# A change to a kernel

A Trainium2 kernel in raw Bass. Each change is traced through the code before it is run; then its result is given, and at the end why.

## The inputs

From the reference program:

~~~python
D_MODEL = 1024
BATCH = 1
SEQ = 256
DEPTH = 1
HEAD_DIM = 64
N_HEADS_FOX = 8
N_HEADS_DIL = 8
D_FOX = N_HEADS_FOX * HEAD_DIM
D_DIL = N_HEADS_DIL * HEAD_DIM
D_MIX = D_FOX + D_DIL
D_PROJ = 3 * D_FOX + 3 * D_DIL + N_HEADS_FOX
DIL_PATTERNS = ((128, 1), (512, 4), (2048, 16))
BLOCK = 128
ROPE_THETA = 10000.0
N_GROUPS = 4
EXPERTS_PER_GROUP = 8
N_EXPERTS = N_GROUPS * EXPERTS_PER_GROUP
TOP_K_INNER = 2
D_EXPERT = 512
EPS = 1e-6
NEG = -1e30
FORGET_BIAS_INIT = 3.0
DEPTH_2 = 2
GRID_W = 64
CTX_LEN = 256
N_DIFF_HEADS = 6
DIFF_HEAD_DIM = 64
DIFF_V_DIM = 2 * DIFF_HEAD_DIM
N_FOURIER_GROUPS = 4
FOURIER_GROUP_DIM = 64
ATTN_QK_W = N_DIFF_HEADS * 2 * DIFF_HEAD_DIM
ATTN_V_W = N_DIFF_HEADS * DIFF_V_DIM
FOURIER_W = N_FOURIER_GROUPS * FOURIER_GROUP_DIM
EVEN_IN_W = 2 * ATTN_QK_W + ATTN_V_W + FOURIER_W
EVEN_MIX_W = ATTN_V_W + FOURIER_W
CONV_K = 3
N_EXPERTS_2 = 16
EC_CAPACITY_FACTOR = 2
D_EXPERT_2 = 1024
ROPE_BASE = 10000.0
Q_BLOCK = 128
N_ODD = DEPTH_2 // 2
def setup_inputs(seed=0):
    out = dict(first_inputs(seed))
    for name, value in second_inputs(seed + 1).items():
        if name != "x":
            out[name + "_2"] = value
    return out
def setup_inputs(seed=0):
    import zlib
    import numpy as np
    out = dict(_drawn_inputs(seed))
    spreads = {}
    factors = {'q_norm_fox': 4.823,
     'k_norm_fox': 3.163,
     'q_norm_dil': 2.936,
     'k_norm_dil': 3.381,
     'out_norm_fox': 2.724,
     'out_norm_dil': 3.616,
     'b_router_group': 8.0,
     'b_router_expert': 4.656,
     'norm_mix_2': 5.848,
     'norm_ffn_2': 6.842,
     'attn_q_norm_2': 8.0,
     'attn_k_norm_2': 8.0,
     'lam_q1_2': 3.204,
     'lam_k1_2': 3.01,
     'lam_q2_2': 4.155,
     'lam_k2_2': 3.607,
     'attn_subln_2': 8.0}
    for name, (base, spread) in spreads.items():
        noise = np.random.default_rng([zlib.crc32(name.encode()), seed]).standard_normal(out[name].shape)
        drawn = base * np.exp(spread * noise) if base else spread * noise
        out[name] = __import__('jax').numpy.asarray(drawn.astype(out[name].dtype))
    for name, factor in factors.items():
        out[name] = (out[name] * factor).astype(out[name].dtype)
    return out
~~~

## The kernel

This version passes the check below. Parts that the changes do not touch are left out, as marked.

~~~python
from contextlib import ExitStack
import numpy as np
import concourse.bass as bass
from concourse import mybir
F32 = mybir.dt.float32
I32 = mybir.dt.int32
ALU = mybir.AluOpType
ACT = mybir.ActivationFunctionType
AX = mybir.AxisListType
P = 128
S = 256
T = S // P
D = 1024
KD = D // P
NC = 512
HD = 64
EPS = 1e-6
NEG = -1e30
SLOTS = 6
C = 32
E1, E2 = 32, 16
GE = 4
G1 = 4
PC = 7
ARENA = 12288
HEAD = 8192
UPPER = 4096
# ... lines 28 to 34 stand in the diff
class Mixture:
    def __init__(self, steps, ne, nf, nd, arrived, done, first, done0, k0, scale, shift, gate, fresh, stage):
        self.stage, self.lent = stage, LENT[stage]
        self.guests = GUESTS if stage == 1 else {}
# ... lines 39 to 45 left out
def rope_tables(ang, half):
    sign = np.where((np.arange(HD) // half) % 2 == 0, -1.0, 1.0)
    return np.cos(ang), np.sin(ang) * sign
def constants():
    p = np.arange(P)
    blocks = lambda a: a.reshape(T, P, -1).transpose(1, 0, 2).reshape(P, -1)
    q, k = np.arange(S)[:, None], np.arange(S)[None, :]
    d = q - k
    causal = np.where(d >= 0, 0.0, NEG)
    count = sum(((d >= 0) & (d % r == 0) & (d // r <= P)).astype(np.float64) for r in (1, 4, 16))
    dilated = np.where(count > 0, np.log(np.maximum(count, 1.0)), NEG)
    pos = np.arange(S, dtype=np.float32)
    inv = (1.0 / (np.float32(10000.0) ** (np.arange(0, HD, 2, dtype=np.float32) / np.float32(HD)))).astype(np.float32)
    a1 = pos[:, None] * inv[None, :]
    cos1, sin1 = rope_tables(np.concatenate([a1, a1], 1), HD // 2)
    nf = HD // 4
    inv2 = (np.float32(10000.0) ** (-np.arange(nf, dtype=np.float32) / np.float32(nf))).astype(np.float32)
    ar = np.floor(pos / HD).astype(np.float32)[:, None] * inv2
    ac = (pos % HD).astype(np.float32)[:, None] * inv2
    cos2, sin2 = rope_tables(np.concatenate([ar, ar, ac, ac], 1), nf)
    ws = 2 * np.pi * ((np.arange(S)[:, None] * np.arange(S)) % S) / S
    wd = 2 * np.pi * ((np.arange(HD)[:, None] * np.arange(HD)) % HD) / HD
    two = np.eye(2)
# ... lines 69 to 75 stand in the diff
        "chan": np.concatenate([np.kron(two, np.cos(wd)), np.kron(two, np.sin(wd))], 1),
        "dftc": blocks(np.cos(ws) / np.sqrt(S * HD)), "dfts": blocks(-np.sin(ws) / np.sqrt(S * HD)),
    }
    at, cols = {}, 0
    for name, a in parts.items():
        at[name] = (cols, a.shape[1])
        cols += a.shape[1]
    return at, np.concatenate([a.astype(np.float32) for a in parts.values()], 1)
CONST_AT, CONST = constants()
COLS = ["norm_mix", "norm_ffn", "out_norm", "norm_mix0", "norm_mix1", "norm_ffn0", "norm_ffn1", "subln", "c", "c_ctx",
        "b00", "b01", "b03", "b04", "b10", "b11", "b13", "b14", "conv0", "conv1", "conv2", "b_forget"]
ROWS = ["q_fox", "k_fox", "q_dil", "k_dil", "q_att", "k_att", "lam_q1", "lam_k1", "lam_q2", "lam_k2", "b_router"]
ROW_W = [HD] * 10 + [G1 + E1]
ROW_AT = dict(zip(ROWS, np.cumsum([0] + ROW_W[:-1]).tolist()))
# ... lines 90 to 99 left out
    items, at = [], {}
# ... lines 101 to 104 left out
        at[stage, n] = len(items)
# ... lines 106 to 112 left out
    after = [[], [(0, 0)], [], [(0, 1)], [(1, 0), (1, 1)], [(3, 0), (3, 1)]]
# ... lines 114 to 126 left out
    after = [[], [(2, 0)], [(2, 1), (4, 0)], [(4, 1)], [(5, 0), (5, 1)], [(6, 0), (6, 1), (7, 0), (7, 1)]]
# ... lines 128 to 135 left out
    after = [[(8, 0), (8, 1)], [(9, 0)], [(9, 1), (10, 0)], [(10, 1), (11, 0), (11, 1)], [], []]
# ... lines 137 to 146 left out
def transformer_blocks(nc, x, ctx_in, w_in, w_out, w_gate, w_up, w_down, ada_w, ada_b, attn_w_in, attn_w_out,
                       conv_w_in, conv_w_out, moe_w_gate, moe_w_up, moe_w_down, router, const_in, cols_in, rows_in, out):
    items, ITEM = plan_items()
    stack = ExitStack()
    with stack:
        def sb(name, shape, dt=F32):
            return stack.enter_context(nc.sbuf_tensor(name, shape, dt))
        def sem(name):
            return stack.enter_context(nc.semaphore(name))
        bank = [stack.enter_context(nc.psum_tensor(f"bank{i}", [P, NC], F32)) for i in range(8)]
        ring_all = sb("ring", [P, SLOTS, KD, NC])
        ring = [ring_all[:, i, :, :] for i in range(SLOTS)]
        n_const = CONST.shape[1]
        room = sb("room", [P, n_const + D + sum(ROW_W)])
        cb, ada_acc, rows = room[:, 0:n_const], room[:, n_const:n_const + D], room[:, n_const + D:]
        cols = sb("cols", [P, len(COLS), KD])
        router_sb = sb("router_sb", [P, KD, G1 + E1 + 2 * E2 + 8])
        low = sb("low", [P, 2 * T * D])
        xn = low[:, 0:T * D].rearrange("p (t d) -> p t d", d=D)
        hT = low[:, T * D:].rearrange("p (k s) -> p k s", s=S)
        h = sb("h", [P, T, D])
        gate_rows = sb("gate_rows", [P, 2, 2, D])
        gate_strips = sb("gate_strips", [P, QW])
# ... lines 170 to 178 stand in the diff
        arena_at = [0]
        def carve(*shape, at=None):
            n = int(np.prod(shape))
            if at is not None:
# ... lines 183 to 191 left out
        def const(name):
            a, n = CONST_AT[name]
            return cb[:, a:a + n]
        def row(name, n=HD):
            return rows[:, ROW_AT[name]:ROW_AT[name] + n]
        def col(name):
            return cols[:, COLS.index(name), :]
        ident = const("ident")
# ... lines 200 to 226 left out
        first_loaded, const_loaded, ctx_loaded, half_loaded = (sem(n + "_loaded") for n in ("first", "const", "ctx", "half"))
# ... lines 228 to 230 left out
        def dve_step(ins):
            chain_at["dve"] += 1
            ins.then_inc(dve_chain, 1)
            nc.vector.wait_ge(dve_chain, chain_at["dve"])
# ... lines 235 to 258 left out
        def norm_act(j, src, i, ready):
# ... lines 260 to 264 left out
            nc.scalar.activation(dst[:, 0, :], src[:, 0, :], ACT.Square, scale=float(D) ** -0.5, accum_out=ss[:, 0:1]).then_inc(sq_done[0], 1)
# ... lines 266 to 269 left out
        def norm_dve(j, src, i, ready):
# ... lines 271 to 275 left out
            nc.vector.tensor_tensor_reduce(out=dst[:, 1, :], in0=src[:, 1, :], in1=src[:, 1, :], scale=1.0 / D, scalar=EPS,
                                           op0=ALU.mult, op1=ALU.add, accum_out=ss[:, 1:2]).then_inc(sq_done[1], 1)
# ... lines 278 to 292 left out
        def keep_pe(n, b=0):
            for _ in range(n):
                nc.tensor.matmul(IDLE[b][:, 0:P], some, some, start=True, stop=True)
# ... lines 296 to 312 left out
        def tr_act(i, t, dst, scale, shift, banks=TR):
            nc.scalar.wait_ge(tr_done, 4 * i + 2 * t + 1)
            for k in range(4):
                bias = zero_col[:, 0:1] if shift is None else shift[:, k:k + 1]
# ... lines 317 to 319 left out
        def tr_dve(i, t, dst, scale, shift, banks=TR):
            nc.vector.wait_ge(tr_done, 4 * i + 2 * t + 2)
            for k in range(4, KD):
                bias = zero_col[:, 0:1] if shift is None else shift[:, k:k + 1]
# ... lines 324 to 369 left out
                    last = nc.tensor.matmul(banks[0][32 * j:32 * j + 32, 0:QW], const("ones")[:, 0:C], acc[:, j * QW:(j + 1) * QW],
                                            start=True, stop=True)
            elif sec % 6 == G_M:
                for n in range(2):
                    last = nc.tensor.matmul(banks[n][:, :], const("ones"), acc[:, n * NC:(n + 1) * NC], start=True, stop=True)
# ... lines 375 to 378 left out
        def ada_use_dve(j, banks):
# ... lines 380 to 387 left out
            if sec == G_M:
# ... lines 389 to 391 left out
                dve.tensor_tensor(g[:, NC:D], g[:, NC:D], banks[1][:, :], ALU.add).then_inc(ada_used, 1)
# ... lines 393 to 404 left out
        def heads(name, units, sq, qn, tmp, first_ready, banks):
# ... lines 406 to 479 left out
            def gain_dve(u):
# ... lines 481 to 489 left out
                dve.tensor_tensor(view(qn[:, q % 2, 0:n]), view(banks[u % NB][:, 0:n]),
                                  r8.unsqueeze(2).broadcast_to([P, nh, HD]), ALU.mult).then_inc(qns, 1)
# ... lines 492 to 499 left out
                if un["rope"]:
                    dve.wait_ge(qgs, q + 1)
                    dve.tensor_tensor(view(qn[:, q % 2, 0:n]), view(sq[:, q % 2, 0:n]),
                                      un["rope"][0].unsqueeze(1).broadcast_to([P, nh, HD]), ALU.mult).then_inc(cosd, 1)
            def rot_pool(u):
# ... lines 505 to 508 left out
                _, sin, half = un["rope"]
# ... lines 510 to 601 left out
        sp_pr_pt = carve(6 * S)
# ... lines 603 to 636 left out
        def lambda_act():
            nc.scalar.wait_ge(lam_steps, 1)
            nc.scalar.activation(small[:, 12:14], small[:, 12:14], ACT.Exp).then_inc(lam_steps, 1)
# ... lines 640 to 653 left out
        def forget_sum_pe():
            nc.tensor.wait_ge(forget_steps, FG_COPIED)
            nc.tensor.matmul(FG, const("stack")[:, C - 8:C], fs, start=True, stop=True).then_inc(forget_steps, 1)
# ... lines 657 to 660 left out
        def forget_act():
            nc.scalar.wait_ge(forget_steps, FG_Z)
            nc.scalar.activation(fa[0:8, :], fa[0:8, :], ACT.Exp, scale=-1.0).then_inc(forget_steps, 1)
            nc.scalar.wait_ge(forget_steps, FG_EXP)
            nc.scalar.activation(fa[0:8, :], fa[0:8, :], ACT.Ln, bias=const("ones")[0:8, 0:1]).then_inc(forget_steps, 1)
# ... lines 666 to 686 left out
        def bias_dve(n):
            nc.vector.wait_ge(cb_mm, n + 1)
            for t in range(T):
                w = P * (t + 1)
                nc.vector.tensor_tensor((bias1 if t else bias0)[:, 2 * n:2 * n + 2, :],
                                        TR[n % 2][:, :].rearrange("p (h k) -> p h k", k=S)[:, :, 0:w],
                                        const(f"causal{t}").unsqueeze(1).broadcast_to([P, 2, w]), ALU.add).then_inc(cb_done, 1)
# ... lines 694 to 711 left out
        def max_dve(u):
# ... lines 713 to 720 left out
            bias = const(f"dilated{t}") if br else (bias1 if t else bias0)[:, hd, :]
            nc.vector.tensor_tensor_reduce(out=sp[:, u % 2, 0:w], in0=bank[2 + u % 2][:, 0:w], in1=bias, scale=-1.0, scalar=3e38,
                                           op0=ALU.add, op1=ALU.min, accum_out=negm[:, u:u + 1]).then_inc(at_m, 1)
        def exp_act(u):
# ... lines 725 to 729 left out
            nc.scalar.activation(pr[:, u % 2, 0:w], sp[:, u % 2, 0:w], ACT.Exp, bias=negm[:, u:u + 1], scale=-1.0,
                                 accum_out=lsum[:, u:u + 1]).then_inc(at_e, 1)
# ... lines 732 to 760 left out
        def out1_dve(g):
            dve = nc.vector
            t, br, _ = att1[8 * g]
            rl = small[:, 96:104]
            dve.wait_ge(at_v, 8 * (g + 1))
            dve.wait_ge(at_e, 8 * (g + 1))
            dve_step(nc.vector.reciprocal(rl, lsum[:, 8 * g:8 * g + 8]))
            nc.vector.tensor_tensor(h[:, t, br * NC:(br + 1) * NC].rearrange("p (h d) -> p h d", d=HD),
                                    bank[5][:, :].rearrange("p (h d) -> p h d", d=HD),
                                    rl.unsqueeze(2).broadcast_to([P, 8, HD]), ALU.mult).then_inc(at_o, 1)
        def out1_act(g):
            t, br, _ = att1[8 * g]
# ... lines 773 to 775 left out
            nc.scalar.activation(sq_junk[:, :], h[:, t, br * NC:(br + 1) * NC], ACT.Square,
                                 accum_out=small[:, 104 + g:105 + g]).then_inc(at_q, 1)
        out1_root = {}
        def out1_sum_dve(g):
            nc.vector.wait_ge(at_q, g + 1)
            sums_added(small[:, 104 + g:105 + g], NC)
            out1_root[g] = chain_at["sums"]
        def out1_norm_dve(g):
            t, br, _ = att1[8 * g]
            sl = h[:, t, br * NC:(br + 1) * NC]
            nc.vector.wait_ge(roots_done, out1_root[g])
            nc.vector.tensor_scalar(sl, sl, small[:, 108 + g:109 + g], float(NC) ** 0.5, ALU.mult, ALU.mult).then_inc(at_n, 1)
        def out1_pool(g):
# ... lines 789 to 805 stand in the diff
            return bank[4 if g == 3 and k >= 2 else 7][:, k * P:(k + 1) * P]
        def turn_out1_pe(g):
            pe = nc.tensor
            t, br, _ = att1[8 * g]
# ... lines 810 to 815 left out
            for k in range(4):
                last = nc.tensor.transpose(turned_out1(g, k), h[:, t, br * NC + k * P:br * NC + (k + 1) * P], ident)
            last.then_inc(on_tr, 1)
        def put_out1_act(g):
            t, br, _ = att1[8 * g]
            nc.scalar.wait_ge(on_tr, g + 1)
            for k in range(2 if g == 3 else 4):
                last = nc.scalar.activation(hT[:, 4 * br + k, t * P:(t + 1) * P], turned_out1(g, k), ACT.Identity,
                                            bias=zero_col[:, 0:1], scale=on_cols[:, 4 * br + k:4 * br + k + 1])
            last.then_inc(on_act, 1)
        def put_out1_dve(g):
            if g < 3:
                return
            t, br, _ = att1[8 * g]
# ... lines 830 to 895 left out
        def unit_gain_dve(n):
# ... lines 897 to 903 left out
            v.tensor_tensor(per_head(csq), per_head(ck[n]), row("k_att").unsqueeze(1).broadcast_to([P, 8, HD]), ALU.mult).then_inc(cu_gained, 1)
# ... lines 905 to 914 left out
        def ctx_load_act():
# ... lines 916 to 920 left out
            nc.scalar.dma_start(rows[:, c:c + 2 * HD], rows_in[:, c:c + 2 * HD].broadcast_to([P, 2 * HD])).then_inc(ctx_loaded, 16)
        def ctx_square_act():
            nc.scalar.wait_ge(ctx_loaded, 64)
            for t in range(T):
                nc.scalar.activation(ctx_junk, ctx_rows[t], ACT.Square, scale=float(D) ** -0.5, accum_out=ctx_ss[:, t:t + 1]).then_inc(ctx_sq, 1)
# ... lines 926 to 937 left out
        def ctx_turn_pe(t, e):
# ... lines 939 to 941 left out
            for b in range(2):
                for k in range(4 * b, 4 * b + 4):
                    last = nc.tensor.transpose(CT[b][:, (k % 4) * P:(k % 4 + 1) * P], ctx_rows[t][:, k::KD], ident)
                last.then_inc(ctx_tr, 1)
        def ctx_put_act(t):
# ... lines 947 to 949 left out
            for k in range(4):
                last = nc.scalar.activation(ctxT[:, k, t * P:(t + 1) * P], CT[0][:, k * P:(k + 1) * P], ACT.Identity,
                                            bias=mod_ctx[:, 0, k:k + 1], scale=mod_ctx[:, 1, k:k + 1])
# ... lines 953 to 964 left out
        def attend1(s):
# ... lines 966 to 970 left out
                yield "values", s - 3
            g, at = divmod(s - 10, 8)
            if g >= 0 and at < 3:
# ... lines 974 to 981 stand in the diff
            yield "proj", (0, 0, 4)
            yield "proj", (1, 0, 4)
            for u in range(6):
                yield "proj", (u, 4 if u < 2 else 0, KD)
                yield "sum", u
                if u:
                    yield "ada_add", 1
# ... lines 989 to 992 left out
                yield "ada_add", ADDS_EARLY[u] - (1 if u else 0)
                if u >= 2:
                    yield "tr", u - 2
            for u in range(6, 12):
# ... lines 997 to 1005 left out
                yield "ada_add", 2 if u < 8 else 1
                if u == 11:
                    yield "bias", 0
                    yield "bias", 1
                yield "proj", (u, 3, 6)
                yield from attend1(s + 1)
                yield "ada_add", 1 if u < 10 else 2
                if u > 6:
                    yield "tr", u - 1
                if u == 11:
                    yield "bias", 2
                    yield "bias", 3
# ... lines 1018 to 1020 left out
                yield "ada_add", 1
# ... lines 1022 to 1025 left out
            yield "out_norm", 3
            yield "turn_out", 3
            yield "out_mm", (0, 1, 0)
        def block1_pe():
# ... lines 1030 to 1039 stand in the diff
                elif what == "forget":
                    if i == 0:
                        forget_strips_pe()
                    elif i == 1:
# ... lines 1044 to 1053 left out
                elif what == "bias":
# ... lines 1055 to 1068 left out
        def load_gate_act(l):
            nc.scalar.dma_start(gate_rows[:, 1, 0, :], ada_b[l:l + 1, G_M * D:(G_M + 1) * D].broadcast_to([P, D])).then_inc(gate_loaded[l][0], 16)
        def load_strips_act(l):
            for j in range(4):
                at = G_F * D + j * QW
# ... lines 1074 to 1085 stand in the diff
                nc.scalar.activation(condT[:, :, c], col(name), ACT.Silu).then_inc(cond_done, 1)
            act.wait_ge(const_loaded, 48)
            lambda_act()
            for what, i in steps1():
# ... lines 1090 to 1103 left out
                    copy_act(i)
                elif what == "out":
                    out1_act(i)
                elif what == "turn_out":
# ... lines 1108 to 1114 stand in the diff
            for name in ("k_fox", "k_dil"):
                dve_step(nc.vector.tensor_scalar(row(name), row(name), float(HD) ** 0.5, None, ALU.mult))
            lambda_dve()
            w1 = router_sb[:, :, 0:G1 + E1]
            dve_step(nc.vector.tensor_tensor(w1, w1, col("norm_ffn").unsqueeze(2).broadcast_to([P, KD, G1 + E1]), ALU.mult))
            for what, i in steps1():
# ... lines 1121 to 1133 left out
                elif what == "ada_add":
# ... lines 1135 to 1137 left out
                elif what == "bias":
# ... lines 1139 to 1163 left out
        act_s = carve(KD, C)
        z_s = carve(QW)
        scaled = carve(T, GE * C)
        wselT = carve(2, S)
        assert arena_at[0] <= UPPER
        r_temps = [carve(T, E1, at=UPPER - 2 * S + n * T * E1) for n in range(6)]
        logits = carve(T, G1 + E1)
# ... lines 1171 to 1174 left out
        rankm, comb = (room[:, spare + n * T * E1:spare + (n + 1) * T * E1].rearrange("p (t e) -> p t e", e=E1) for n in range(2))
        assert spare + 2 * T * E1 <= n_const + D + ROW_AT["b_router"]
# ... lines 1177 to 1180 left out
        lg_mm, rt_act, rt_dve, rk_mm = sem("logits_mm"), sem("route_act"), sem("route_dve"), sem("rank_mm")
# ... lines 1182 to 1187 left out
        LG = [bank[1], bank[0]]
        shift_row = router_sb[:, 0, E2:2 * E2]
        def logits_pe(m, c0, n, banks):
            pe, i = nc.tensor, 2 * m + 1
# ... lines 1192 to 1199 stand in the diff
                    nc.tensor.matmul(LG[0][:, P:P + n], const("ones"), shift_row, start=True, stop=True)
                for k in range(KD):
                    last = nc.tensor.matmul(LG[t][:, 0:n], hT[:, k, t * P:(t + 1) * P], router_sb[:, k, c0:c0 + n],
                                            start=(k == 0), stop=(k == KD - 1))
                last.then_inc(lg_mm, 1)
# ... lines 1205 to 1212 stand in the diff
                nc.vector.wait_ge(norm_roots[t], 2 * m + 2)
                ins = nc.vector.scalar_tensor_tensor(logits[:, t, 0:n], LG[t][:, 0:n], rs[:, t:t + 1], extra, ALU.mult, ALU.add)
                dve_step(ins)
        def router_dve(l):
            v = nc.vector
            w = router_sb[:, :, G1 + E1 + l * E2:G1 + E1 + (l + 1) * E2]
            spent = router_sb[:, :, 0:E2]
            v.wait_ge(ada_used, job_at[6 * l + SC_F, 0] + 1)
            dve_step(v.tensor_tensor(spent, w, mod[:, l, 2, :].unsqueeze(2).broadcast_to([P, KD, E2]), ALU.mult))
            dve_step(v.tensor_reduce(shift_row, spent.rearrange("p k e -> p e k"), AX.X, ALU.add))
# ... lines 1223 to 1286 stand in the diff
        aff = r_temps[0][:, :, 0:E2]
        workT, maskT, slotT = (xgT[0:E2, 2 * n:2 * n + 2, :].rearrange("p a b -> p (a b)") for n in range(3))
# ... lines 1289 to 1332 stand in the diff
        y_closed = sem("y_closed")
        GU = [bank[0], bank[1]]
        SUMS, WT = bank[2], bank[3]
        XG = [bank[0], bank[1], bank[2], bank[3]]
# ... lines 1337 to 1354 left out
        for stage in (2, 3):
            at = ITEM["moe", stage - 1]
            for i in range(6 * E2):
# ... lines 1358 to 1394 left out
        def gather_act(M, k, g, r):
            for kk in range(0, KD, 2):
                nc.scalar.wait_ge(M.gathered, nth_group(M, KD * g + kk + 1, KD, r, k))
                bias = zero_col[:, 0:1] if M.shift is None else M.shift[:, kk:kk + 1]
                nc.scalar.activation(xgT[:, gathered_at(M, g) + kk, :], XG[kk % 4][:, 0:GE * C], ACT.Identity, bias=bias,
                                     scale=M.scale[:, kk:kk + 1]).then_inc(M.xg_act, 1)
        def gather_dve(M, k, g, r):
            v = nc.vector
            for kk in range(1, KD, 2):
                v.wait_ge(M.gathered, nth_group(M, KD * g + kk + 1, KD, r, k))
                bias = zero_col[:, 0:1] if M.shift is None else M.shift[:, kk:kk + 1]
                v.tensor_scalar(xgT[:, gathered_at(M, g) + kk, :], XG[kk % 4][:, 0:GE * C], M.scale[:, kk:kk + 1], bias,
                                ALU.mult, ALU.add).then_inc(M.xg_dve, 1)
        def select_dve(M, k, g, r, looped):
# ... lines 1409 to 1420 left out
            iota = const("iota").unsqueeze(1).unsqueeze(1).broadcast_to([P, T, GE, C])
            rank = rank.unsqueeze(3).broadcast_to([P, T, GE, C])
            v.tensor_tensor(four(scaled[:, :, :]), iota, rank, ALU.is_equal).then_inc(M.sel, 1)
            v.wait_ge(M.sel, nth_group(M, 2 * g + 1, 2, r, k))
            v.tensor_tensor(scaled[:, :, :], scaled[:, :, :], rs.unsqueeze(2).broadcast_to([P, T, GE * C]), ALU.mult).then_inc(M.sel, 1)
            v.tensor_tensor(four(wsel[:, b, :]), iota, rank, ALU.is_equal).then_inc(M.wsel, 1)
# ... lines 1427 to 1500 left out
        def down_pe(M, k, e, r):
# ... lines 1502 to 1506 left out
            for part in range(M.nd):
# ... lines 1508 to 1510 left out
                w = wait_moe_item(pe, M, i, r, k).rearrange("p (k n) -> p k n", n=D)
# ... lines 1512 to 1529 left out
        def back_pe(M, k, e, r):
# ... lines 1531 to 1533 left out
            for n, order in enumerate((((0, 0), (0, 2), (1, 1), (1, 3)), ((0, 1), (0, 3), (1, 0), (1, 2)))):
                if n:
                    pe.wait_ge(M.y, nth(M, 8 * e + 4, 8, r, k))
                for t, j in order:
                    rows_, at = slice(32 * j, 32 * j + 32), (j % 2) * QW
                    nc.tensor.matmul(Y[2 * t + j // 2][:, at:at + QW], wselT[rows_, e % 2, t * P:(t + 1) * P], z_s[rows_, :],
                                     start=(n == 0 and e == 0 and M.fresh), stop=(n == 1 and e == M.ne - 1 and M.gate is not None)).then_inc(M.y, 1)
# ... lines 1541 to 1574 left out
        def turn_act_dve(M, k, e, r):
            nc.vector.wait_ge(M.act, nth(M, e + 1, 1, r, k))
            nc.vector.transpose(act_s[:, 0:M.w // C, :].rearrange("p k c -> p (k c)"), silu_s[:, 0:M.w]).then_inc(M.a_turned, 1)
# ... lines 1578 to 1698 left out
        def pass_pool(M, k):
# ... lines 1700 to 1702 left out
            with pool.Fori(0, LOOPS) as r:
                for g in (2, 3):
# ... lines 1705 to 1708 left out
                    nc.gpsimd.tensor_copy(cm_g[:, b, :], comb[:, :, bass.ds(at, GE)]).then_inc(M.staged, 1)
        def load_expert(M, k, e, r, looped, src, free):
            def put(i, rows_):
# ... lines 1712 to 1714 left out
                if i in M.lent:
                    n = M.lent[i]
                    nc.sync.dma_start(lent[n].rearrange("p (k n) -> p k n", n=rows_.shape[2]), rows_).then_inc(lent_arrived[n], 16)
                    return
                slot = ring_place(M, i) % SLOTS
                nc.sync.dma_start(ring[slot][:, :, :].rearrange("p a b -> p (a b)").rearrange("p (k n) -> p k n", n=rows_.shape[2]),
                                  rows_).then_inc(M.arrived[slot], 16)
            def put_pair(i, rows_):
# ... lines 1723 to 1725 left out
                slots = ring_all[:, at % SLOTS:at % SLOTS + 2, :, :].rearrange("p s a b -> p (s a b)")
                nc.sync.dma_start(slots.rearrange("p (k n) -> p k n", n=rows_.shape[2]), rows_).then_inc(arrived[at % SLOTS], 16)
# ... lines 1728 to 1777 left out
        MX = Mixture(kind1, E1, 1, 1, [sem(f"more_arrived{i}") for i in range(SLOTS)], sem("more_item_done"), 0, 0, 1, col("norm_ffn"), None,
# ... lines 1779 to 1783 left out
        def more_passes(eng, passes, hint, one_pass, at_end=None):
            name = f"more_passes_{eng.engine.name}"
            eng.br_lt(passes, 1, on_true=name + "_none", on_false=name).branch_hint(hint)
            with nc.body(name, valid_engines=[eng.engine]):
                with eng.Fori(0, passes) as p:
                    one_pass(p)
                if at_end:
                    eng.wait_ge(MX.done, (passes * (MX.per * E1)))
# ... lines 1792 to 1794 left out
        def more_dve(p):
            nc.vector.tensor_scalar(rankm[:, :, :], rankm[:, :, :], -float(C), None, ALU.add).then_inc(shifted, 1)
# ... lines 1797 to 1928 left out
        def max2_dve(u):
            for m in range(2):
                w = 2 * u + m
                nc.vector.wait_ge(a2_s, w + 1)
                nc.vector.tensor_reduce(negm2[:, w:w + 1], bank[2 + m][:, :], AX.X, ALU.max, negate=True).then_inc(a2_m, 1)
        def exp2_act(u):
            for m in range(2):
# ... lines 1936 to 1939 left out
                nc.scalar.activation(pr2[w % 4], bank[2 + m][:, :], ACT.Exp, bias=negm2[:, w:w + 1],
                                     accum_out=lsum2[:, w:w + 1]).then_inc(a2_e, 1)
# ... lines 1942 to 1995 left out
        def out2_sum_dve(g):
            v = nc.vector
            _, nh = out2_rows(g)
# ... lines 1999 to 2009 left out
        def out2_norm_dve(g):
# ... lines 2011 to 2013 left out
            nc.vector.tensor_tensor(o, o, small[:, 216:216 + nh].unsqueeze(2).broadcast_to([P, nh, DV]), ALU.mult).then_inc(a2_o, 1)
# ... lines 2015 to 2338 left out
        def _(sp):
            for t in range(T):
                sp.dma_start(xn[:, t, :], x[0, t * P:(t + 1) * P, :]).then_inc(rows_moved[t], 16)
            sp.dma_start(cols[:, :, :], cols_in.rearrange("p (n k) -> p n k", k=KD)).then_inc(first_loaded, 16)
            sp.dma_start(ident, const_in[:, 0:P]).then_inc(first_loaded, 16)
            for half, landed in enumerate((half_loaded, arrived[0])):
                of = slice(4 * half, 4 * half + 4)
                first = w_in[0][:, items[0][1]:items[0][1] + NC].rearrange("(p k) n -> p k n", p=P)
                sp.dma_start(ring[0][:, of, :], first[:, of, :]).then_inc(landed, 16)
            sp.dma_start(router_sb[:, :, :], router.rearrange("(p k) n -> p k n", k=KD)).then_inc(const_loaded, 16)
            sp.dma_start(rows[:, :], rows_in.broadcast_to([P, sum(ROW_W)])).then_inc(const_loaded, 16)
# ... lines 2350 to 2362 left out
                sp.wait_ge(M2[1].y_added, 4 + 2 * (t + 1))
                sp.dma_start(out[0, t * P:(t + 1) * P, :], xn[:, t, :]).then_inc(rows_moved[t], 16)
            for t in range(T):
                sp.wait_ge(rows_moved[t], 32)
# ... lines 2367 to 2373 stand in the diff
            pass_pool(M1, 0)
            ctx_root_pool()
            for n in range(T):
# ... lines 2377 to 2383 left out
        def _(act):
# ... lines 2385 to 2402 left out
        def _(dve):
# ... lines 2404 to 2424 left out
        def _(pe):
# ... lines 2426 to 2478 left out
~~~

## The check

Each version is built for the chip and then run in the instruction-level simulator with its race detector on. The run must end, and the outputs must be finite and agree with the reference within bounds. A version can fail by a data race, a semaphore race, a deadlock, NaN or inf, wrong values, a read of memory that it has not written, or a refusal by the build. The simulator fills memory that was never written with NaN and refuses most reads of bytes that still belong to an earlier tile. The race detector takes semaphore waits and drains, with what follows from them, as order. Queue order serves between TensorE's matmuls and transposes, except in the row-tile case below; on another engine it does not order a compute instruction's write after an earlier compute instruction's read, whatever the distance. It also counts as data races, when nothing orders them, two engines on one PSUM bank and 32-partition quadrant, reads included; two matmuls from different row tiles of one tiling mode into one bank and quadrant; and two Pool instructions in which different Q7 cores both read or both write the same 16 partitions, the cores being counted from each operand's start partition. A wait on an engine's compute instruction covers its earlier compute instructions. Most reads of SBUF or PSUM bytes last written under another tensor's name are refused, padding included.

## Change 1, to the kernel above

~~~diff
--- before.py
+++ after.py
@@ -28,7 +28,7 @@
 QW = D // 4
 LENT = {0: {}, 1: {4: "room", 5: "arena", 6: "upper", 9: "gate_rows", 10: "low"},
         2: {4: "arena", 5: "upper", 6: "room", 9: "gate_rows", 10: "low"}, 3: {4: "upper", 5: "arena", 6: "room", 9: "gate_rows", 10: "low"}}
-FILL = (20, 5, 5, 25, 9, 22, 12, 7, 4, 9, 4)
+FILL = (8, 5, 5, 25, 25, 22, 12, 7, 4, 9)
 CTX_LOAD, CTX_TURN, UNITS, UNIT_TURN = 20, {21: 0, 22: 1}, {24: 0, 28: 1}, {25: 0, 26: 1}
 PAIRED = (4, 14)
 LAM_INIT = 0.8 - 0.6
@@ -69,7 +69,7 @@
     parts = {
         "ident": np.eye(P), "before": p[:, None] < p[None, :], "ones": np.ones((P, P)),
         "stack": p[:, None] % C == np.arange(C)[None, :],
-        "iota": np.repeat(np.arange(C)[None, :], P, 0),
+        "iota": np.repeat(1 + np.arange(C)[None, :], P, 0),
         "causal0": causal[:P, :P], "causal1": causal[P:, :],
         "dilated0": dilated[:P, :P], "dilated1": dilated[P:, :],
         "cos1": blocks(cos1), "sin1": blocks(sin1), "cos2": blocks(cos2), "sin2": blocks(sin2),
@@ -170,9 +170,8 @@
         mod = sb("mod", [P, 2, 4, KD])
         mod_ctx = sb("mod_ctx", [P, 2, KD])
         condT = sb("condT", [P, KD, 2])
-        columns = sb("columns", [P, 9 + KD + 1 + 1])
+        columns = sb("columns", [P, 9 + KD + 1])
         zero_col, minus_half, on_cols = columns[:, 0:1], columns[:, 1:9], columns[:, 9:10 + KD]
-        one_cell = columns[0:1, 10 + KD:11 + KD]
         small = sb("small", [P, 224])
         flag = sb("flag", [P, 1], I32)
         arena = sb("arena", [P, ARENA])
@@ -789,17 +788,20 @@
             root_pool(small[:, 108 + g:109 + g], small[:, 104 + g:105 + g])
         on_tr, on_act, on_dve = sem("on_tr"), sem("on_act"), sem("on_dve")
         on_steps = sem("on_loaded_and_turned")
-        on_row = sp_pr_pt[0:1, 0:D + P]
+        on_rows = sp_pr_pt[0:KD + 1, 0:P]
         sub_col = on_cols[:, KD:KD + 1]
+        def gain_rows_load_act():
+            a = COLS.index("out_norm") * KD
+            nc.scalar.dma_start(on_rows[0:KD, :].rearrange("k (q a) -> k q a", a=KD),
+                                cols_in[:, a:a + KD].rearrange("(k q) a -> k q a", k=KD)).then_inc(on_steps, 16)
+            a = COLS.index("subln") * KD
+            nc.scalar.dma_start(on_rows[KD:KD + 1, :].rearrange("k (q a) -> k q a", a=KD),
+                                cols_in[0:P // KD, a:a + KD].unsqueeze(0)).then_inc(on_steps, 16)
         def gain_cols_pe():
-            nc.tensor.wait_ge(on_steps, 16)
-            for k in range(KD + 1):
-                if k == KD:
-                    nc.tensor.wait_ge(first_loaded, 48)
-                last = nc.tensor.matmul(bank[3][:, k:k + 1], on_row[:, k * P:(k + 1) * P], one_cell, start=True, stop=True)
-            last.then_inc(on_steps, 1)
+            nc.tensor.wait_ge(on_steps, 32)
+            nc.tensor.matmul(bank[3][:, 0:KD + 1], on_rows, ident[0:KD + 1, 0:KD + 1], start=True, stop=True).then_inc(on_steps, 1)
         def gain_cols_dve():
-            nc.vector.wait_ge(on_steps, 17)
+            nc.vector.wait_ge(on_steps, 33)
             dve_step(nc.vector.tensor_copy(on_cols[:, :], bank[3][:, 0:KD + 1]))
             nc.vector.tensor_scalar(sub_col, sub_col, (1.0 - LAM_INIT) * float(2 * HD) ** 0.5, None, ALU.mult)
         def turned_out1(g, k):
@@ -974,8 +976,9 @@
                 yield ("out", "out_sum", "out_norm")[at], g
             for step in AFTER1.get(s, ()):
                 yield step
-            if 18 <= s < 24:
-                yield "ada_add", 1
+            if s in ADDS_LATE:
+                yield "ada_add", ADDS_LATE[s]
+        ADDS_LATE = {18: 1, 19: 3, 20: 2}
         ADDS_EARLY = (1, 2, 2, 2, 3, 2)
         def steps1():
             yield "strips", 0
@@ -1030,10 +1033,9 @@
             pe = nc.tensor
             pe.wait_ge(setup_done, 1)
             keep_pe(FILL[4])
-            gain_cols_pe()
-            keep_pe(FILL[10])
             tr_pe(0, 0, xn_ready(0, 0), AB)
             tr_pe(0, 1, xn_ready(0, 1), own=True)
+            gain_cols_pe()
             for what, i in steps1():
                 if what == "proj":
                     h1["proj_pe"](*i)
@@ -1074,12 +1076,9 @@
                 nc.scalar.dma_start(gate_strips[32 * j:32 * j + 32, :], ada_b[l:l + 1, at:at + QW].broadcast_to([C, QW])).then_inc(gate_loaded[l][1], 16)
         def block1_act():
             act = nc.scalar
-            a = COLS.index("out_norm") * KD
-            act.dma_start(on_row[:, 0:D].rearrange("o (p k) -> o p k", k=KD), cols_in[:, a:a + KD].unsqueeze(0)).then_inc(on_steps, 16)
-            a = COLS.index("subln") * KD
-            act.dma_start(on_row[:, D:D + P].rearrange("o (p k) -> o p k", k=KD), cols_in[0:P // KD, a:a + KD].unsqueeze(0)).then_inc(first_loaded, 16)
+            gain_rows_load_act()
             norm_act(0, xn, 0, [(rows_moved[0], 16)])
-            act.wait_ge(first_loaded, 48)
+            act.wait_ge(first_loaded, 32)
             tr_act(0, 0, hT, col("norm_mix"), None, AB)
             tr_act(0, 1, hT, col("norm_mix"), None)
             for c, name in enumerate(("c", "c_ctx")):
@@ -1108,7 +1107,7 @@
                     put_out1_act(i)
         def block1_dve():
             norm_dve(0, xn, 0, [(rows_moved[1], 16)])
-            nc.vector.wait_ge(first_loaded, 48)
+            nc.vector.wait_ge(first_loaded, 32)
             tr_dve(0, 0, hT, col("norm_mix"), None, AB)
             tr_dve(0, 1, hT, col("norm_mix"), None)
             nc.vector.wait_ge(const_loaded, 48)
@@ -1192,8 +1191,7 @@
             for t in range(T):
                 if t:
                     tr_pe(i, t, out_ready(m, t), banks)
-                    if m == 1:
-                        keep_pe(FILL[7])
+                    keep_pe(FILL[7])
                 for s_, v in hT_ready(i, t):
                     pe.wait_ge(s_, v)
                 if m and t == 0:
@@ -1205,8 +1203,8 @@
         def logits_act(i, banks):
             for t in range(T):
                 raw_act(i, t, banks)
-        def logits_dve(m, n, extra):
-            for t in range(T):
+        def logits_dve(m, n, extra, only=None):
+            for t in range(T) if only is None else (only,):
                 nc.vector.wait_ge(lg_mm, 2 * m + t + 1)
                 if m and t == 0:
                     dve_step(nc.vector.tensor_copy(extra, LG[0][:, P:P + n]))
@@ -1223,64 +1221,66 @@
             dve_step(v.tensor_tensor(w, w, mod[:, l, 3, :].unsqueeze(2).broadcast_to([P, KD, E2]), ALU.mult))
         def bc(a, *shape):
             return a.broadcast_to([P, *shape])
-        def first_max_dve(z, iota, n, best, eq, idx):
+        TAKEN, UNLIKE = 1e30, 2e30
+        eq_g, pen_g, zg = r_temps[0][:, :, 0:G1], r_temps[0][:, :, G1:2 * G1], r_temps[0][:, :, 2 * G1:3 * G1]
+        first8, pair8 = r_temps[4][:, :, 0:8], r_temps[4][:, :, 8:16]
+        zrest, zexp, zsel, taken = r_temps[1], r_temps[2], r_temps[3], r_temps[5]
+        gmax, gidx, gsum, nbest, esum, gtop = (small[:, 120 + 2 * n:122 + 2 * n] for n in range(6))
+        def route1_tile_dve(t):
             v = nc.vector
-            dve_step(v.tensor_reduce(best, z, AX.X, ALU.max))
-            dve_step(v.tensor_tensor(eq, z, bc(best.unsqueeze(2), T, n), ALU.is_equal))
-            dve_step(v.scalar_tensor_tensor(eq, eq, -64.0, bc(iota.unsqueeze(1), T, n), ALU.mult, ALU.add))
-            dve_step(v.tensor_reduce(idx, eq, AX.X, ALU.min))
-            dve_step(v.tensor_tensor(eq, eq, bc(idx.unsqueeze(2), T, n), ALU.is_equal))
-        one_g, one_a, one_b = r_temps[0][:, :, 0:G1], r_temps[1], r_temps[2]
-        zsel, zg, taken = r_temps[3], r_temps[4][:, :, 0:G1], r_temps[5][:, :, :]
-        gmax, gidx, gsum, best1, best2, eidx, ediff, gtop = (small[:, 120 + 2 * n:122 + 2 * n] for n in range(8))
-        gpen = r_temps[4][:, :, 8:8 + G1]
+            z, of = logits[:, t, 0:G1], slice(t, t + 1)
+            logits_dve(0, G1 + E1, row("b_router", G1 + E1), t)
+            v.tensor_reduce(gmax[:, of], z, AX.X, ALU.max, negate=True).then_inc(rt_dve, 1)
+            v.wait_ge(rt_dve, 3 * t + 1)
+            dve_step(v.tensor_scalar(eq_g[:, t, :], z, gmax[:, of], 0.0, ALU.add, ALU.is_equal))
+            dve_step(v.scalar_tensor_tensor(eq_g[:, t, :], eq_g[:, t, :], -64.0, const("iota")[:, 0:G1], ALU.mult, ALU.add))
+            dve_step(v.tensor_reduce(gidx[:, of], eq_g[:, t, :], AX.X, ALU.min))
+            dve_step(v.tensor_scalar(pen_g[:, t, :], eq_g[:, t, :], gidx[:, of], NEG, ALU.not_equal, ALU.mult))
+            dve_step(v.tensor_tensor(zsel[:, t, :].rearrange("p (g e) -> p g e", g=G1), logits[:, t, G1:].rearrange("p (g e) -> p g e", g=G1),
+                                     pen_g[:, t, :].unsqueeze(2).broadcast_to([P, G1, E1 // G1]), ALU.add))
+            dve_step(v.max(first8[:, t, :], zsel[:, t, :]))
+            v.tensor_scalar(nbest[:, of], first8[:, t, 0:1], -1.0, None, ALU.mult).then_inc(rt_dve, 1)
+            dve_step(v.tensor_copy(pair8[:, t, 0:2], first8[:, t, 0:2]))
+            dve_step(v.match_replace(zrest[:, t, :], pair8[:, t, :], zsel[:, t, :], TAKEN))
+            v.tensor_scalar(taken[:, t, :], zrest[:, t, :], TAKEN, None, ALU.is_equal).then_inc(rt_dve, 1)
         def route1_dve():
             v = nc.vector
-            logits_dve(0, G1 + E1, row("b_router", G1 + E1))
-            iota = const("iota")
-            first_max_dve(logits[:, :, 0:G1], iota[:, 0:G1], G1, gmax, one_g, gidx)
-            v.tensor_tensor(zg, logits[:, :, 0:G1], bc(gmax.unsqueeze(2), T, G1), ALU.subtract).then_inc(rt_dve, 1)
-            dve_step(v.tensor_scalar(gpen, one_g, -NEG, NEG, ALU.mult, ALU.add))
-            dve_step(v.tensor_tensor(zsel[:, :, :].rearrange("p t (g e) -> p t g e", g=G1),
-                                     logits[:, :, G1:].rearrange("p t (g e) -> p t g e", g=G1),
-                                     gpen.unsqueeze(3).broadcast_to([P, T, G1, E1 // G1]), ALU.add))
-            first_max_dve(zsel[:, :, :], iota, E1, best1, one_a[:, :, :], eidx)
-            dve_step(v.scalar_tensor_tensor(zsel[:, :, :], one_a[:, :, :], 2 * NEG, zsel[:, :, :], ALU.mult, ALU.add))
-            first_max_dve(zsel[:, :, :], iota, E1, best2, one_b[:, :, :], eidx)
-            v.tensor_tensor(taken, one_a[:, :, :], one_b[:, :, :], ALU.add).then_inc(rt_dve, 1)
-            v.tensor_tensor(ediff, best2, best1, ALU.subtract).then_inc(rt_dve, 1)
-            v.wait_ge(rt_act, 2)
-            dve_step(v.tensor_reduce(gsum, zg, AX.X, ALU.add))
-            dve_step(v.scalar_tensor_tensor(gsum, ediff, 1.0, gsum, ALU.add, ALU.mult))
-            dve_step(v.reciprocal(gtop, gsum))
-            dve_step(v.tensor_tensor(ediff, ediff, gtop, ALU.mult))
-            dve_step(v.tensor_tensor(comb[:, :, :], one_a[:, :, :], bc(gtop.unsqueeze(2), T, E1), ALU.mult))
-            dve_step(v.tensor_tensor(zsel[:, :, :], one_b[:, :, :], bc(ediff.unsqueeze(2), T, E1), ALU.mult))
-            dve_step(v.tensor_tensor(comb[:, :, :], comb[:, :, :], zsel[:, :, :], ALU.add))
+            dve_step(v.memset(pair8, UNLIKE))
+            for t in range(T):
+                route1_tile_dve(t)
+            v.wait_ge(rt_dve, 6)
+            v.wait_ge(rt_act, 4)
+            dve_step(v.tensor_tensor(comb[:, :, :], taken[:, :, :], zexp[:, :, :], ALU.mult))
+            dve_step(v.tensor_reduce(esum, comb[:, :, :], AX.X, ALU.add))
+            dve_step(v.tensor_tensor(esum, esum, gsum, ALU.mult))
+            dve_step(v.reciprocal(gtop, esum))
+            dve_step(v.tensor_tensor(comb[:, :, :], comb[:, :, :], bc(gtop.unsqueeze(2), T, E1), ALU.mult))
             v.wait_ge(rk_mm, 1)
-            dve_step(v.tensor_tensor(zsel[:, :, :], bank[1][:, 0:T * E1].rearrange("p (t e) -> p t e", t=T), taken, ALU.mult))
-            dve_step(v.scalar_tensor_tensor(rankm[:, :, :], zsel[:, :, :], -1.0, taken, ALU.add, ALU.add))
             v.tensor_reduce(small[:, 140:141], bank[1][:, T * E1:(T + 1) * E1], AX.X, ALU.max).then_inc(rt_dve, 1)
+            dve_step(v.scalar_tensor_tensor(rankm[:, :, :], bank[1][:, 0:T * E1].rearrange("p (t e) -> p t e", t=T), 1.0, taken[:, :, :],
+                                            ALU.add, ALU.mult))
         def flag_dve():
             v = nc.vector
             iota = const("iota")
-            v.wait_ge(rt_dve, 4)
-            dve_step(v.tensor_scalar(small[:, 144:144 + PC], iota[:, 1:1 + PC], float(C), small[:, 140:141], ALU.mult, ALU.is_lt))
+            v.wait_ge(rt_dve, 7)
+            dve_step(v.tensor_scalar(small[:, 144:144 + PC], iota[:, 0:PC], float(C), small[:, 140:141], ALU.mult, ALU.is_lt))
             dve_step(v.tensor_reduce(small[:, 141:142], small[:, 144:144 + PC], AX.X, ALU.add))
             v.tensor_copy(flag[:, :], small[:, 141:142]).then_inc(flag_done, 1)
         def route1_act():
-            nc.scalar.wait_ge(rt_dve, 1)
-            nc.scalar.activation(zg, zg, ACT.Exp).then_inc(rt_act, 1)
-            nc.scalar.wait_ge(rt_dve, 3)
-            nc.scalar.activation(ediff, ediff, ACT.Exp).then_inc(rt_act, 1)
+            for t in range(T):
+                nc.scalar.wait_ge(rt_dve, 3 * t + 1)
+                nc.scalar.activation(zg[:, t, :], logits[:, t, 0:G1], ACT.Exp, bias=gmax[:, t:t + 1], accum_out=gsum[:, t:t + 1]).then_inc(rt_act, 1)
+                nc.scalar.wait_ge(rt_dve, 3 * t + 2)
+                nc.scalar.activation(zexp[:, t, :], zsel[:, t, :], ACT.Exp, bias=nbest[:, t:t + 1]).then_inc(rt_act, 1)
         def rank_pe():
-            keep_pe(FILL[0])
-            nc.tensor.wait_ge(rt_dve, 2)
             R = bank[1]
+            nc.tensor.wait_ge(rt_dve, 3)
             nc.tensor.matmul(R[:, 0:E1], const("before"), taken[:, 0, :], start=True, stop=True)
             nc.tensor.matmul(R[:, E1:2 * E1], const("ones"), taken[:, 0, :], start=True, stop=False)
+            nc.tensor.matmul(R[:, 2 * E1:3 * E1], const("ones"), taken[:, 0, :], start=True, stop=False)
+            keep_pe(FILL[0])
+            nc.tensor.wait_ge(rt_dve, 6)
             nc.tensor.matmul(R[:, E1:2 * E1], const("before"), taken[:, 1, :], start=False, stop=True)
-            nc.tensor.matmul(R[:, 2 * E1:3 * E1], const("ones"), taken[:, 0, :], start=True, stop=False)
             nc.tensor.matmul(R[:, 2 * E1:3 * E1], const("ones"), taken[:, 1, :], start=False, stop=True).then_inc(rk_mm, 1)
             keep_pe(FILL[1])
         CAP = 2 * S // E2
@@ -1289,44 +1289,49 @@
         best8 = xgT[0:E2, 6, 0:8]
         onesT = xgT[0:E2, 8:10, :].rearrange("p a b -> p (a b)")
         aff_steps = sem("aff_steps")
-        AF_Z, AF_EXP, AF_COMB, AF_TURNED, AF_SLOT, AF_BACK = range(1, 7)
+        AF_Z, AF_EXP, AF_COMB, AF_TURNED, AF_MASK, _, AF_BOTH, AF_BACK = range(1, 9)
         def route2_dve(l):
             v = nc.vector
             logits_dve(1 + l, E2, router_sb[:, 1, E2:2 * E2])
             z = logits[:, :, 0:E2]
             dve_step(v.tensor_reduce(gmax, z, AX.X, ALU.max))
             v.tensor_tensor(aff, z, bc(gmax.unsqueeze(2), T, E2), ALU.subtract).then_inc(aff_steps, 1)
-            v.wait_ge(aff_steps, 6 * l + AF_EXP)
+            v.wait_ge(aff_steps, 8 * l + AF_EXP)
             dve_step(v.tensor_reduce(gsum, aff, AX.X, ALU.add))
             dve_step(v.reciprocal(gtop, gsum))
             v.tensor_tensor(comb[:, :, 0:E2], aff, bc(gtop.unsqueeze(2), T, E2), ALU.mult).then_inc(aff_steps, 1)
             dve_step(v.memset(onesT, 1.0))
-            v.wait_ge(aff_steps, 6 * l + AF_TURNED)
+            v.wait_ge(aff_steps, 8 * l + AF_TURNED)
             left = bank[1][0:E2, 0:S]
             for n in range(CAP // 8):
                 dve_step(v.max(best8, left))
                 dve_step(v.match_replace(workT, best8, left, -1.0))
                 left = workT
-            dve_step(v.tensor_scalar(maskT, workT, 0.0, None, ALU.is_lt))
-            dve_step(v.tensor_tensor_scan(slotT, onesT, maskT, 0.0, ALU.mult, ALU.add))
-            v.tensor_tensor(slotT, slotT, maskT, ALU.mult).then_inc(aff_steps, 1)
-            v.wait_ge(aff_steps, 6 * l + AF_BACK)
-            dve_step(v.tensor_scalar(rankm[:, :, 0:E2], bank[2][:, 0:T * E2].rearrange("p (t e) -> p t e", t=T), -1.0, None, ALU.add))
+            v.tensor_scalar(maskT, workT, 0.0, None, ALU.is_lt).then_inc(aff_steps, 1)
+            v.wait_ge(aff_steps, 8 * l + AF_MASK)
+            v.tensor_tensor_scan(slotT, onesT, maskT, 0.0, ALU.mult, ALU.add).then_inc(aff_steps, 1)
+            slots, chosen = (bank[2][:, n * T * E2:(n + 1) * T * E2].rearrange("p (t e) -> p t e", t=T) for n in range(2))
+            v.wait_ge(aff_steps, 8 * l + AF_BOTH)
+            dve_step(v.tensor_copy(rankm[:, :, 0:E2], chosen))
+            v.wait_ge(aff_steps, 8 * l + AF_BACK)
+            dve_step(v.tensor_tensor(rankm[:, :, 0:E2], slots, rankm[:, :, 0:E2], ALU.mult))
         def route2_act(l):
-            nc.scalar.wait_ge(aff_steps, 6 * l + AF_Z)
+            nc.scalar.wait_ge(aff_steps, 8 * l + AF_Z)
             nc.scalar.activation(aff, aff, ACT.Exp).then_inc(aff_steps, 1)
         def route2_pe(l):
             pe = nc.tensor
             keep_pe(FILL[2], 1)
-            pe.wait_ge(aff_steps, 6 * l + AF_COMB)
+            pe.wait_ge(aff_steps, 8 * l + AF_COMB)
             for t in range(T):
                 last = nc.tensor.transpose(bank[1][0:E2, t * P:(t + 1) * P], comb[:, t, 0:E2], ident)
             last.then_inc(aff_steps, 1)
             keep_pe(FILL[3], 1)
-            pe.wait_ge(aff_steps, 6 * l + AF_SLOT)
-            for t in range(T):
-                last = nc.tensor.transpose(bank[2][:, t * E2:(t + 1) * E2], slotT[:, t * P:(t + 1) * P], ident[0:E2, 0:E2])
-            last.then_inc(aff_steps, 1)
+            for n, (rows_, step) in enumerate(((maskT, AF_MASK), (slotT, AF_BOTH))):
+                pe.wait_ge(aff_steps, 8 * l + step)
+                for t in range(T):
+                    at = ((1 - n) * T + t) * E2
+                    last = nc.tensor.transpose(bank[2][:, at:at + E2], rows_[:, t * P:(t + 1) * P], ident[0:E2, 0:E2])
+                last.then_inc(aff_steps, 1)
         STEPS = ("sel", "wsel", "staged", "gathered", "xg_act", "xg_dve", "g_act", "u_dve", "turned", "silu", "act",
                  "a_turned", "z", "w_turned", "wT", "y", "y_added")
         kind1, kind2 = ([sem(f"{kind}_{n}") for n in STEPS] for kind in ("m1", "m2"))
@@ -2367,7 +2372,6 @@
         @block.gpsimd
         def _(pool):
             nc.gpsimd.memset(zero_col[:, :], 0.0)
-            nc.gpsimd.memset(one_cell, 1.0)
             nc.gpsimd.memset(minus_half[:, :], -0.5).then_inc(setup_done, 1)
             block1_pool()
             norm_pool(1)
~~~

### Trace

1. Hunks in order.
- FILL: new counts, ten entries instead of eleven.
- "iota": now 1..32.
- `columns`: one column narrower, `one_cell` gone.
- Gain columns: `on_rows` [9,128] in `sp_pr_pt`, two DMAs on `on_steps`, one matmul into bank[3], waits 32 and 33.
- `ADDS_LATE`: 1, 3, 2 at s=18, 19, 20.
- `block1_pe`: `gain_cols_pe` moved after the two `tr_pe` calls.
- Act and dve waits on `first_loaded`: 48 becomes 32.
- `logits_pe`: `keep_pe` now for every m. `logits_dve`: `only` argument.
- route1: per tile, `rt_dve` 3 per tile, `rt_act` 2 per tile. `rank_pe`: new matmul order in bank[1].
- route2: `aff_steps` 8 per layer, two pairs of transposes into bank[2].
- Pool: memset of `one_cell` removed.

2. FILL use. `FILL[10]` was read only in the removed line, so index 9 is the highest left. Printed uses are 0 to 4 and 7. This closes.

3. Gain columns. `on_rows[0:KD]` takes 8 rows of 128 and row 8 takes `subln`, so every element of `on_rows` that the matmul reads is written by the two DMAs (32 counts). `lhsT` is [9,128] and `rhs` is ident[0:9,0:9]: out[m,n] = on_rows[n,m], in columns 0..8 of bank[3]. `on_cols` is 9 wide. The matmul increments to 33 and the DVE waits for 33. `first_loaded` now gets only the `cols` and `ident` DMAs, 32 in all, and the printed waits are 32. Is ident present for the matmul? The preceding `tr_pe` calls transpose with it; their waits are left out. Whether bank[3] belongs to `AB` is also not printed. The removed memset has no remaining reader in print.

4. ADDS_LATE. 1+3+2 = 6, the same as six single adds at s = 18..23. The total agrees. The generator reads the name when it runs, after the assignment.

5. route1, increments. Tile 0: `gmax` gives rt_dve 1, `nbest` 2, `taken` 3. Tile 1 gives 4, 5, 6. The wait `3 * t + 1` is 1 and 4; the ACT waits are 1, 2, 4, 5. ACT gives 4 in `rt_act`, and the DVE waits for 4. The `small[:, 140:141]` reduce makes 7, and `flag_dve` waits for 7. Counts close.

6. route1, data. `pair8` is filled with 2e30 and then columns 0:2 receive the top two, so `match_replace` marks two values with 1e30. `taken` tests that value exactly. `gmax` is negated, so `z + gmax == 0` marks the maximum. exp of -1e30 is 0. The result taken·zexp/(esum·gsum) is the old product of both softmaxes. r_temps[0] uses 12 of 32 columns, r_temps[4] uses 16 of 32. `small` 120..131 is below 140. rankm = (count + 1)·taken matches an iota that starts at 1, with 0 for not taken; `iota[:, 0:PC]` is the old 1..7. This closes.

7. rank_pe, bank. Tile 0 logits are in bank[1] and tile 1 in bank[0]. Does the early write to bank[1] meet a DVE read? PE waits for rt_dve 3, which comes after the tile 0 read of `LG[0]`; the tile 1 read is on bank[0]. This closes.

8. rank_pe, written bits. The order is now: R[:,32:64] start=True with ones·taken0; R[:,64:96] start=True; later R[:,32:64] start=False with before·taken1. The Trainium skill's PSUM page says that a starting matmul clears the bits of the whole 2 KiB bank in the quadrants it writes. All 128 partitions are written, so the start at columns 64:96 clears the bits of columns 32:64. The last matmul into 32:64 then finds clear bits and overwrites. Tile 1 ranks lose the count from tile 0. Before the change the second group opened only after the first had ended. Two tokens of one expert then share a rank: finite, wrong values. `FILL[0]` matmuls in between cannot put a partial sum back correctly. Columns 64:96 still accumulate unless those fills touch the bank.

9. route2, counts for l=0. DVE Z 1, ACT exp 2, comb 3, PE transposes 4, mask 5. PE waits 5, transposes `maskT` and increments; DVE scans and increments. These two come in either order and make 6 and 7. Nobody waits for 6, and 7 needs both. Then the `slotT` transposes make 8. For l=1 the base is 8. There is no deadlock and no ambiguous wait.

10. route2, bank[2]. Mask transposes (n=0) go to at = (2+t)·16, columns 32 and 48; slot transposes (n=1) go to columns 0 and 16. `chosen` is columns 32:64 and `slots` 0:32, so the columns fit. Is the copy ordered against the second pair? DVE runs `v.wait_ge(aff_steps, 8 * l + AF_BOTH)` and then `tensor_copy(rankm[:, :, 0:E2], chosen)`, a read of bank[2] on 128 partitions. PE runs `pe.wait_ge(aff_steps, 8 * l + step)` with step AF_BOTH, then transposes to `bank[2][:, 0:16]` and 16:32, also on 128 partitions.

11. Does anything order these? Both are released by the same value 7. The copy's only increment is `dve_chain`, which no printed line of `route2_pe` waits on. The DVE's wait for 8 comes after the copy and holds only the following multiply. PE does not wait on DVE after 7. Disjoint columns do not help: the check counts two engines on one bank and quadrant, and the PSUM page describes such a pair as a collision with wrong reads. The suspicion stands, on every schedule, for l=0 and again for l=1.

12. Weighing. Two faults remain: cleared bits in `rank_pe`, which give finite wrong ranks visible only when outputs are compared, and the bank[2] conflict in `route2_dve` against `route2_pe`, which the race detector meets during the run. The race should be reported before any comparison of outputs. The forecast is a data race on PSUM bank 2, with wrong values behind it.

Verdict before the run: it fails with a data race (chance of passing: 3 in 100).

### Result

The version failed with a data race.

~~~text
RaceCondition: Single-core race (core 0)
READ(room) without proper synchronization with prior op WRITE(room) that updates first_loaded to 32, but this READ only waited on first_loaded >= 0. The prior op is SDMA packets on HWDGE queue of SP (qSPDynamicHW) engines 0,1,2,3,4,5,6,7,8,9,10,11,12,13,14,15 (#3 on engine 0).
Prior Instruction I-55 :  SP DMACopy out=[dt.float32@room_set:[[4708, 128], [1, 128]]] in=[dt.float32@in_const_set:[[3008, 128], [1, 128]]] queue=qSPDynamicHW mode=Copy oob_is_err=True cce_op=AluOpType.bypass single_packet=False ant_dge_precooked=True  update:S[first_loaded]+=16
Current Instruction I-5940 :  PE Matmult wait:S[xn_done0]>=1 out=[dt.float32@bank4_set:[[512, 128], [1, 128]]] in=[dt.float32@room_set:[[4708, 128], [1, 128]], dt.float32@h_set:[[2048, 128], [8, 128]]] start_tensor_calc=True stop_tensor_calc=True is_transpose=True tile_size=(128, 128) tile_position=(0, 0) 
~~~

## Trying a fix

The message says that PE instruction I-5940, a transpose into bank4, reads `room` having waited on `first_loaded` >= 0, while I-55, the SP load of the 128 `ident` columns, brings it to 32. The old `gain_cols_pe` waited for `first_loaded` 48 ahead of `tr_pe(0, 0, ...)`. Change 1 drops that wait and moves the call behind both transposes; `on_steps` 32 says nothing of `ident` either. The transpose waits on `xn_done0`, so PE needs its own wait for 32, both SP loads, before the first `tr_pe`. That keeps the new place of the gain matmul. The faults of steps 8 and 11 are mended too: columns 64:96 must open without a second start, and the `chosen` copy must follow the last bank[2] transposes.

~~~diff
--- before.py
+++ after.py
@@ -1034,4 +1034,5 @@
             pe.wait_ge(setup_done, 1)
             keep_pe(FILL[4])
+            pe.wait_ge(first_loaded, 32)
             tr_pe(0, 0, xn_ready(0, 0), AB)
             tr_pe(0, 1, xn_ready(0, 1), own=True)
@@ -1278,5 +1279,5 @@
             nc.tensor.matmul(R[:, 0:E1], const("before"), taken[:, 0, :], start=True, stop=True)
             nc.tensor.matmul(R[:, E1:2 * E1], const("ones"), taken[:, 0, :], start=True, stop=False)
-            nc.tensor.matmul(R[:, 2 * E1:3 * E1], const("ones"), taken[:, 0, :], start=True, stop=False)
+            nc.tensor.matmul(R[:, 2 * E1:3 * E1], const("ones"), taken[:, 0, :], start=False, stop=False)
             keep_pe(FILL[0])
             nc.tensor.wait_ge(rt_dve, 6)
@@ -1312,7 +1313,6 @@
             v.tensor_tensor_scan(slotT, onesT, maskT, 0.0, ALU.mult, ALU.add).then_inc(aff_steps, 1)
             slots, chosen = (bank[2][:, n * T * E2:(n + 1) * T * E2].rearrange("p (t e) -> p t e", t=T) for n in range(2))
-            v.wait_ge(aff_steps, 8 * l + AF_BOTH)
+            v.wait_ge(aff_steps, 8 * l + AF_BACK)
             dve_step(v.tensor_copy(rankm[:, :, 0:E2], chosen))
-            v.wait_ge(aff_steps, 8 * l + AF_BACK)
             dve_step(v.tensor_tensor(rankm[:, :, 0:E2], slots, rankm[:, :, 0:E2], ALU.mult))
         def route2_act(l):
~~~

Count 32 covers the `cols` and `ident` loads, and SP issues both without a printed wait, so no deadlock arises. In `rank_pe` the start at columns 32:64 leaves 64:96 clear, so the first matmul there overwrites and both sums survive. With `AF_BACK` at 8, no transpose writes bank[2] during either DVE read. The remaining risk is in left-out lines: whether bank[3] or the banks of the added `FILL[7]` matmuls meet another reader. Chance of passing: 77 in 100.

The patched version stopped with an error in the simulator.

~~~text
RuntimeError: I-6616: start=False matmul into bank1 outside an open accumulation group in that PSUM bank (none started, already stopped, or the data belongs to another group): missing start=True?
~~~

### A second try, on top of the first

The first error is gone: the run passes the `ident` read and stops at I-6616, a start=False matmul into bank1. The patch of step 8 fell short by its stop flag. In `rank_pe` the start at columns 32:64 now opens one group for 32:96, but `before` times `taken[:, 1, :]` into 32:64 still carries `stop=True`. It ends the bank's group, and the last matmul, into 64:96 with `start=False`, comes after it: the message's "already stopped". That I-6616 is this one is likely, since the opening at 64:96 follows an unstopped start. `back_pe` shows the accepted form: two column halves of one Y bank share one start and one stop. A repair has to leave the stop to the last matmul alone.

~~~diff
--- before.py
+++ after.py
@@ -1282,5 +1282,5 @@
             keep_pe(FILL[0])
             nc.tensor.wait_ge(rt_dve, 6)
-            nc.tensor.matmul(R[:, E1:2 * E1], const("before"), taken[:, 1, :], start=False, stop=True)
+            nc.tensor.matmul(R[:, E1:2 * E1], const("before"), taken[:, 1, :], start=False, stop=False)
             nc.tensor.matmul(R[:, 2 * E1:3 * E1], const("ones"), taken[:, 1, :], start=False, stop=True).then_inc(rk_mm, 1)
             keep_pe(FILL[1])
~~~

One start at 32:64, three matmuls without a start and one stop at the end now form a single group in bank[1]. The arithmetic is unchanged, and `rk_mm` still rises on the last matmul, so the DVE reads only after the group has closed. The risk is that the opening matmul at 64:96 was the refused one, though `back_pe` opens its second halves alike. Later routing, `route2` included, may still hide a fault in left-out lines. Chance of passing: 82 in 100.

The patched version passed the check.

The run confirms the three mends together; none was tested alone, the bank[2] hunk never met its own message, and the patched version was not run on a chip. They cure the faults, but give up the overlap of the `chosen` copy with the `slotT` transposes. "must open without a second start" and "has to leave the stop to the last matmul alone" are too strong: the third group could start after the second stops. "must follow" is too: another bank would also serve. So is "PE needs its own wait for 32": a PE wait on something that follows from another engine's wait for 32 would also order the read.

## Why change 1 failed

What decides is that a load counts as landed for an engine that has waited for its full count, or for something that follows from it, and not for one that has waited for nothing that shows it; here PE had waited for neither before its first `tr_pe`. The rule is in the message, and the Trainium skill's page "DMA: Bandwidth & Descriptors" agrees. Before the change, PE's wait in `gain_cols_pe()` stood ahead of every `tr_pe`. A chip could be harmed: the transpose may multiply by stale bytes, though timing may usually hide it. The first try's error has its own rule: in this kernel, the simulator takes a matmul with `start=False` only inside a group still open in that bank.

The trace in hindsight. The forecast of a data race was right but by a wrong cause: the trace ranked the bank[2] conflict first. Step 3 asked whether `ident` is present, but only for the gain matmul, and left the `tr_pe` calls that read it first: "their waits are left out". The message shows no wait that covers the load, and the removed `first_loaded` wait was printed. Step 12 is false in "Two faults remain"; there are three, with the `ident` read. Steps 8 and 10 to 11 found real hazards by the code and the skill page, but no run met either one unmended: both were patched in the first try, and the error at I-6616 came from the stop flag that the patch left in place. The results do not settle them. Nor do they bear out "visible only when outputs are compared" in step 12: the message at I-6616 also names data that belongs to another group, so the simulator might have refused the unmended order of step 8 before any comparison.

To carry over. When a change moves or removes a helper that holds a wait, list every semaphore that engine waited on there and find what else orders each later reader of the same load, here every PE use of `ident`; a wait on another engine covers it only where this engine then waits on something that follows from that wait, and a wait that orders only the other operand does not cover it.
